# Two-layer block of four gated mixing branches with modulated normalisation

A Trainium2 kernel in Tile, and a series of changes to it. Each change is traced through the code, then its result is given.

The kernel carries 768 tokens, 512 of them in `x` and 256 in context, through two layers held on chip as the transposed pair `xT["h"]` and `xT["l"]`. `prologue` computes the first modulation, normalises the tokens and starts the first projection; in each layer `interleave` then alternates the branch work of `mixers` with the projections of `fill`, which also advances the modulation sums in `side`. `merge` gates and sums the four branches into `zs`, and `finish` multiplies `zs` by `w_out`, adds the residual and, in layer 0, leaves `next_x` calls that write the next layer's `xT`. Weights arrive by DMA in two halves, are split into high and low parts by ScalarE and VectorE, and enter the TensorE as three products per contraction step. Tile dependencies order the engines, and the `bufs` count of each tag limits how many tiles are live at once.

## The inputs

The reference program's inputs, by name, type and shape:

~~~text
x: float32 [1, 512, 1024]
c: float32 [1, 1024]
ctx: float32 [1, 256, 1024]
c_ctx: float32 [1024]
w_mod: float32 [2, 1024, 3072]
b_mod: float32 [2, 3072]
g_pre: float32 [2, 1024]
g_post: float32 [2, 1024]
w_in: float32 [2, 1024, 10768]
a_q_norm: float32 [2, 64]
a_k_norm: float32 [2, 64]
w_sink: float32 [2, 8]
sg_ln_g: float32 [2, 512]
sg_ln_b: float32 [2, 512]
sg_w: float32 [2, 4, 128, 128]
sg_b: float32 [2, 4, 128]
m_conv: float32 [2, 3, 1536]
m_b_i: float32 [2, 2, 4]
m_b_f: float32 [2, 2, 4]
m_norm: float32 [2, 512]
w_branch: float32 [2, 4, 512, 1024]
w_out: float32 [2, 1024, 1024]
~~~

## The kernel

This version passes the check below. Parts that the changes do not touch are left out, as marked.

~~~python
from contextlib import ExitStack
import numpy as np
import concourse.bass as bass
import concourse.tile as tile
from concourse import mybir
from concourse._compat import with_exitstack
F32 = mybir.dt.float32
F32R = mybir.dt.float32r
AF = mybir.ActivationFunctionType
ALU = mybir.AluOpType
AX = mybir.AxisListType
PSUM = bass.MemoryType.PSUM
DRAM = bass.MemoryType.DRAM
D = 1024
KT = 8
XT = 4
NT = 6
NTOK = 768
SEQ = 512
EPS = 1e-6
NEG = -1.0e30
UW = 2176
def _in_units():
    r = lambda a, n: list(range(a, a + n))
    units = {}
    units["a_kv"] = r(512, 256) + r(5632, 16)
# ... lines 27 to 45 left out
IN_UNITS = _in_units()
UNIT_POS = {n: i for i, n in enumerate([n for n in IN_UNITS if n != "a_kv"])}
MERGE0 = 6672
OFF = 250
NEXT_AT = (0,1)
PP_FROM = 3
RATIO = ((1.5, 1.3, 1.5), (1.2, 0.4, 1.5))
LAGS = ((1,1),(2,2))
LEAD = (4,6)
LAG = 26.0
SIDE_UNITS = ([(0, i) for i in range(8, 12)] + [(1, i) for i in range(8)], [(1, i) for i in range(8, 12)])
SIDE_FROM = (30, 10)
SIDE_RATE = (0.8, 0.6)
SIDE_K = 1
AFTER = {(0, 6): "g_v0", (0, 7): "g_v1", (2, 0): "g_u0", (2, 3): "g_u1"}
FILL_ORDER = (
    "w_kv w_q0 gate0_0 m0 m1 a_q1 m2 m3 m_o0 gate0_1 w_q1 t0_2 m4 gate1_0 t2_3 gate1_1 gate2_0 t3_3 t0_0 t2_0 gate2_1 t1_1 t1_0 gate3_0 m_o1 m5 t0_3 t1_3 t2_1 t0_1 t3_1 gate3_1 t1_2",
    "a_q1 m0 w_kv gate0_0 w_q0 m1 m2 g_v0 m3 w_q1 t1_1 m4 m_o0 gate0_1 t1_2 g_v1 t3_0 t0_2 m_o1 gate1_0 m5 t2_2 t0_3 g_u0 g_u1 gate1_1 t3_2 t2_0 gate2_0 gate2_1 t3_3 gate3_0 t3_1 gate3_1 t0_1 t1_3")
FIRST1 = (("x",1),("kv",4),("q",2),("kv",9),("w",1),("q",9))
FIRST0 = (("kv", 3), ("q", 3), ("kv", 9), ("w", 1), ("q", 9))
SPOTS = [{} if "g_v0" in f.split() else AFTER for f in FILL_ORDER]
GROUPS = (((4, 5, 0, 1), (2, 3)), ((0, 1), (2, 3)))
EARLY = [(l, int(n[1]), int(n[3])) for l in range(2) for n in FILL_ORDER[l].split() if n[0] == "t"]
WHOLE = [(l, b, j) for l in range(2) for b in range(4) for j in range(KT) if (l, b, j // 2) not in EARLY]
@with_exitstack
def tile_hybrid_block(ctx, tc, A, out):
    nc = tc.nc
    sy, act, dve, pool, pe = nc.sync, nc.scalar, nc.vector, nc.gpsimd, nc.tensor
    const = ctx.enter_context(tc.tile_pool(name="const", bufs=1))
    xtp = ctx.enter_context(tc.tile_pool(name="xt", bufs=1))
    wp = ctx.enter_context(tc.tile_pool(name="w", bufs=2))
    bigp = ctx.enter_context(tc.tile_pool(name="big", bufs=4))
    mp = ctx.enter_context(tc.tile_pool(name="m", bufs=8))
    vp = ctx.enter_context(tc.tile_pool(name="v", bufs=2))
    tp = ctx.enter_context(tc.tile_pool(name="t", bufs=2))
    yp = ctx.enter_context(tc.tile_pool(name="y", bufs=8))
    ps_s = ctx.enter_context(tc.tile_pool(name="ps_s", bufs=2, space=PSUM))
    ps_b = ctx.enter_context(tc.tile_pool(name="ps_b", bufs=1, space=PSUM))
    ps_d = ctx.enter_context(tc.tile_pool(name="ps_d", bufs=3, space=PSUM))
    dp = ctx.enter_context(tc.tile_pool(name="dram", bufs=1, space=DRAM))
    def S():
        return ps_s.tile([128, 1024], F32, tag="s", name="s")
    def B():
        return ps_b.tile([128, 512], F32, tag="b", name="b")
    def DB():
        return ps_d.tile([128, 512], F32, tag="d", name="d")
    def BIG(shape, dt=F32):
        return bigp.tile(shape, dt, tag="big", name="big")
    def M(n=768, dt=F32):
        return mp.tile([128, n], dt, tag="m", name="m")
    def V6(shape, dt=F32):
        return vp.tile(shape, dt, tag="v", name="v")
    def T1():
        return tp.tile([128, 256], F32, tag="t1", name="t1", bufs=7)
    def ST():
        return tp.tile([128, 512], F32, tag="st", name="st", bufs=3)
    def XS(p=128, n=256):
        return tp.tile([p, n], F32, tag="xs", name="xs", bufs=4)
    def YD(n):
        return yp.tile([128, n], F32, tag="yd", name="yd")
    def YX(n):
        return yp.tile([128, n], F32, tag="yx", name="yx", bufs=12)
    def G48(n=48):
        return yp.tile([128, n], F32, tag="g", name="g", bufs=3)
    def v3(ap, k):
        return ap.rearrange("p (k n) -> p k n", k=k)
    def bc(ap, shape):
        return ap.to_broadcast(shape)
    def rd(ap):
        return ap.bitcast(F32)
    def ctile(name, shape):
        return const.tile(shape, F32, tag=name, name=name)
    cT = const.tile([128, KT, 2], F32, tag="cT", name="cT")
    act.dma_start(out=cT, in_=A["c_both"])
    cth = const.tile([128, KT, 2], F32, tag="cth", name="cth")
# ... lines 121 to 126 left out
    ident_r = const.tile([128, 128], F32R, tag="ident", name="ident")
# ... lines 128 to 137 left out
    ones = const.tile([128, 128], F32, tag="ones", name="ones")
    dve.memset(ones, 1.0)
    mhalf = const.tile([128, 8], F32, tag="mhalf", name="mhalf")
    dve.memset(mhalf, -0.5)
    FIRST = ["a_kv", "a_q0"]
    FILL = [f.split() for f in FILL_ORDER]
    BRANCHES = (0, 1, 3, 2)
    stream = []
    for l in range(2):
        stream += [("in", l, n) for n in FIRST + FILL[l][:1]] + [None] * (len(FILL[l]) - 1)
        for bi, b in enumerate(BRANCHES):
            for j in range(KT):
                if (l, b, j // 2) not in EARLY:
                    stream.append(("br", l, b, j))
                elif j % 2 == 0:
                    stream.append(("bp", l, b, j // 2))
                if (bi, j) in SPOTS[l]:
                    stream.append(("in", l, SPOTS[l][bi, j]))
        stream += [("out", l, i) for _ in GROUPS[l] for i in range(4)]
    def src_of(d):
# ... lines 158 to 164 left out
            return A["w_br"][WHOLE.index(d[1:])], 1536
        if d[0] == "bp":
            return A["w_bp"][EARLY.index(d[1:])], 1024
        return A["w_out"][d[1], d[2]], 2048
    ready = {}
    state = {"next": 0}
    def start_load(i):
        src, n = src_of(stream[i])
        hn = n // 2
        def half(j):
            raw = wp.tile([128, UW // 2], F32, tag="wr", name="wr", bufs=3)
            ins = sy.dma_start(out=raw[:, :hn], in_=src[:, j * hn:(j + 1) * hn])
            if i == 1:
                last[:] = [ins.ins]
            return raw[:, :hn]
        raws = [half(j) for j in range(2)] if i < 2 else [None, None]
        def split(halves=(0, 1)):
            if 0 in halves:
                ready[i] = tuple(wp.tile([128, UW], F32R, tag=t, name=t) for t in ("wh", "wl"))
            wh, wl = ready[i]
            for j in halves:
                raw = raws[j] if i < 2 else half(j)
                sl = slice(j * hn, (j + 1) * hn)
                act.copy(wh[:, sl], raw)
                dve.tensor_sub(wl[:, sl], raw, rd(wh[:, sl]))
        return split
    def emit_load(i):
        start_load(i)()
    def take(d, ahead=1):
        i = state["next"]
        assert stream[i] == d, (stream[i], d)
        state["next"] = i + 1
        for j in range(i, i + 1 + ahead):
            if j < len(stream) and j not in ready and stream[j] is not None:
                emit_load(j)
        return ready[i]
    def mm(o, l, r, start, stop):
        pe.matmul(o, l, r, start=start, stop=stop)
    modc, sums = {}, {}
    gates = [dp.tile([2, D], F32, name=f"gates{l}") for l in range(2)]
    gate_g, gate_c = {}, {}
    def side(units):
        def load(l, i, half):
            raw = wp.tile([128, UW // 2], F32, tag="wr", name="wr", bufs=3)[:, :1024]
            sy.dma_start(out=raw, in_=A["w_mod"][l, i][:, half * 1024:half * 1024 + 1024])
            return v3(raw, 4)
        sums = None
        for l, i in units:
            ns = 2 if l == 0 or i < 8 else 1
            for half in range(2):
                raw = load(l, i, half)
                yield
                if half == 0:
                    if sums is not None:
                        side_sums(*sums)
                    acc = [T1() for _ in range(ns)]
                    sums = (l, i, acc)
                for k in range(4):
                    kk = 4 * half + k
                    for s in range(ns):
                        if kk == 0:
                            dve.tensor_scalar(acc[s], raw[:, k, :], cH[:, kk, s:s + 1], None, op0=ALU.mult)
                        else:
                            dve.scalar_tensor_tensor(out=acc[s], in0=raw[:, k, :], scalar=cH[:, kk, s:s + 1],
                                                     in1=acc[s], op0=ALU.mult, op1=ALU.add)
                    if k % SIDE_K == SIDE_K - 1 and k < 3:
                        yield
        yield
        side_sums(*sums)
    def side_sums(l, i, acc):
        ns = len(acc)
        pc = DB()
        for s in range(ns):
            for h in range(2):
                mm(pc[:, 2 * s + h:2 * s + h + 1], acc[s][:, h * 128:h * 128 + 128], ones[:, 0:1], True, True)
        if (l, i) in ((1, 0), (0, 8), (1, 8)):
            n = 16 if i == 0 else 8
            raw = const.tile([128, 2, n], F32, tag=f"sums{n}", name="sums", bufs=1)
            bcol = const.tile([128, n], F32, tag=f"bcol{n}", name="bcol", bufs=1)
            gcol = const.tile([128, 8], F32, tag="gcol", name="gcol", bufs=2)
            small(out=bcol, in_=A["b_col"][l][:, 0:16] if n == 16 else A["b_col"][l][:, 16:24])
            small(out=gcol, in_=A["g_pre"][l] if n == 16 else A["g_pcol"][l])
            sums[l, i // 8] = (raw, bcol, gcol)
        raw, bcol, gcol = sums[l, i // 8]
        c = 2 * i if i < 8 else 2 * i - 16
        act.copy(raw[:, :ns, c:c + 2], pc[:, :2 * ns].rearrange("p (s h) -> p s h", s=ns))
        if i == 7:
            dve.tensor_add(raw, raw, bc(bcol.rearrange("p (o n) -> p o n", o=1), [128, 2, 16]))
            mc = modc[l] = const.tile([128, KT, 4], F32, tag="modc", name="modc", bufs=2)
            rv = raw.rearrange("p s (j h) -> p j s h", h=2)
            dve.tensor_copy(mc[:, :, 2:4], rv[:, :, :, 0])
            dve.scalar_tensor_tensor(out=mc[:, :, 0:2], in0=rv[:, :, :, 1], scalar=1.0,
                                     in1=bc(gcol.rearrange("p (n o) -> p n o", o=1), [128, 8, 2]),
                                     op0=ALU.add, op1=ALU.mult)
        elif i == 11:
            raw = raw[:, :ns, :]
            for op, t in ((ALU.add, bcol), (ALU.mult, gcol)):
                dve.tensor_tensor(out=raw, in0=raw, in1=bc(t.rearrange("p (o n) -> p o n", o=1), [128, ns, 8]), op=op)
            pt = DB()
            pe.transpose(pt[:8 * ns, :128], raw.rearrange("p s n -> p (s n)"), ident)
            rows = T1()[:8 * ns, :128]
            act.copy(rows, pt[:8 * ns, :128])
            sy.dma_start(out=gates[l][:ns].rearrange("s (n c) -> (s n) c", n=8), in_=rows)
    def load_gates(l, i):
        if i % 2 == 0:
            g = gate_g[l, i // 2] = M(512)
            sy.dma_start(out=g, in_=bc(gates[l][0:1, i * 256:i * 256 + 512], [128, 512]))
        if l == 0:
            gate_c[i] = XS()
            sy.dma_start(out=gate_c[i], in_=bc(gates[l][1:2, i * 256:i * 256 + 256], [128, 256]))
    def rstd(r, ss, n, cnt, eps, post=1.0):
        dve.tensor_scalar(r, ss, 1.0 / cnt, eps, op0=ALU.mult, op1=ALU.add)
        pool.tensor_tensor(out=r, in0=r, in1=mhalf[:, :n], op=ALU.pow)
        if post != 1.0:
            dve.tensor_scalar(r, r, post, None, op0=ALU.mult)
        return r
    xT = {}
    def new_xT():
        xT["h"] = xtp.tile([128, KT, NTOK], F32R, tag="xh", name="xh")
        xT["l"] = xtp.tile([128, KT, NTOK], F32R, tag="xl", name="xl")
    def load_mod(i):
        src = A["w_mod"][0, i]
        parts = {2: ((wp, "wh", UW, 8),), 3: ((wp, "wl", UW, 8),), 4: ((vp, "v", 1536, 6), (mp, "m", 768, 2)),
                 5: ((vp, "v", 1536, 6), (mp, "m", 768, 2)),
                 6: ((mp, "m", 768, 3), (mp, "m", 768, 3), (mp, "m", 768, 2))}.get(i, ((bigp, "big", 3072, 8),))
        w = []
        for p, tag, size, n in parts:
            raw = p.tile([128, size], F32, tag=tag, name=tag)
# ... lines 293 to 297 left out
    def small(out, in_):
        with tc.issue_after(last[0]):
            sy.dma_start(out=out, in_=in_)
    def prologue():
        bcol = const.tile([128, 16], F32, tag="bcol16", name="bcol", bufs=1)
        gp = const.tile([128, KT], F32, tag="gpre", name="gpre")
        b1 = const.tile([128, KT], F32, tag="b1", name="b1")
        mc = modc[0] = const.tile([128, KT, 4], F32, tag="modc", name="modc", bufs=2)
# ... lines 306 to 312 left out
        def sums_of(j):
            ps = pm[j % len(pm)]
            for k in range(KT):
                q = 32 * (k % 4)
                mm(ps[q:q + 32, :256], cP[:, k, :], wm[j][k], k < 4, k >= 4)
        def rows_of(j):
            rows[j] = T1()
            act.copy(rows[j], pm[j % len(pm)][:, :256])
        def column(j):
            ps = pm[j % len(pm)]
            for h in range(2):
                mm(ps[:, 256 + 2 * h:258 + 2 * h], rows[j][:, h * 128:h * 128 + 128], sel, True, True)
            dve.tensor_scalar(mc[:, j, 2:4], ps[:, 256:258], bcol[:, 2 * j:2 * j + 1], None, op0=ALU.add)
            dve.tensor_scalar(mc[:, j, 0:2], ps[:, 258:260], b1[:, j:j + 1], gp[:, j:j + 1],
                              op0=ALU.add, op1=ALU.mult)
        def xa(t):
            return xx[t // 3][:, t % 3, :]
# ... lines 330 to 341 left out
        def back(t, ps):
            act.copy(xa(t)[:, 0:384], ps[:, 0:384])
            dve.tensor_copy(xa(t)[:, 384:1024], ps[:, 384:1024])
        def channels(j):
            tmp = M(768)
            js = slice(j * 128, j * 128 + 128)
            for c, o, n, v in ((0, 0, 3, xx[0][:, :, js]), (0, 3, 1, xx[1][:, 0:1, js]), (1, 4, 2, xx[1][:, 1:3, js])):
                act.activation(tmp[:, o * 128:(o + n) * 128].rearrange("p (t q) -> p t q", t=n), v, AF.Identity,
                               bias=mc[:, j, 2 + c:3 + c], scale=mc[:, j, c:c + 1])
            dve.tensor_copy(xT["h"][:, j, :], tmp)
            dve.tensor_sub(xT["l"][:, j, :], tmp, rd(xT["h"][:, j, :]))
        def warm(n):
            for _ in range(n):
                mm(pm[0][:, 272:512], ident, cP.rearrange("p k n -> p (k n)")[:, 16:256], True, True)
        with tc.manual_schedule(engines={mybir.EngineType.PE, mybir.EngineType.Activation, mybir.EngineType.DVE, mybir.EngineType.SP}):
            wm = [load_mod(0)]
            for i in range(2):
                xx.append(BIG([128, 3, D]))
                for t in range(3 * i, 3 * i + 3):
                    sy.dma_start(out=xa(t), in_=A["x"][t] if t < XT else A["ctx"][t - XT])
            split0 = start_load(0)
            wm += [load_mod(i) for i in range(1, 4)]
            pm += [B()]
            sums_of(0)
            done = []
            jk = V6([128, D])
            r = squares(0)
            wm += [load_mod(i) for i in range(4, KT)]
# ... lines 370 to 376 left out
                if t > 0:
                    back(t - 1, done[t - 1])
            column(0)
            warm(4)
            split0((0,))
            back(NT - 1, done[NT - 1])
            wh, wl = take(("in", 0, "a_kv"), 0)
            w = held["w"] = v3(wh[:, :8 * 272], 8), v3(wl[:, :8 * 272], 8)
            s2, s3 = S(), S()
            acc = [DB(), DB(), DB(), s2[:, 0:512], s2[:, 512:1024]]
            pm += [s3[:, 0:512], s3[:, 512:1024]]
            sums_of(1)
            channels(0)
            rows_of(1)
            warm(2)
            column(1)
            warm(4)
            split0((1,))
            for j in range(KT):
                if j + 1 < KT:
                    channels(j + 1)
                for i, (ps, t) in enumerate(zip(acc, TILES)):
                    if i == 2 and j + 2 < KT:
                        sums_of(j + 2)
                        rows_of(j + 2)
                    if i == 2 and j in (4, 6):
                        split1((j // 2 - 2,))
                    if i == 4 and j + 2 < KT:
                        column(j + 2)
                    tok_step(ps, w, 272, t, j)
        for ps, t in zip(acc, TILES):
            held[t] = ps
    TOK_US = 2.65
    def in_unit(l, name):
        n = 272 if name == "a_kv" else 256
        wh, wl = take(("in", l, name), 0 if name == "a_q0" else 1)
        return v3(wh[:, :8 * n], 8), v3(wl[:, :8 * n], 8)
    def tok_mm(w, n, t):
        ps = DB()
        for k in range(KT):
            tok_step(ps, w, n, t, k)
        return ps
# ... lines 419 to 425 left out
    SEGX, SEGC = slice(0, SEQ), slice(SEQ, NTOK)
    def seg_mm(wh, wl, mh, ml, nk, seg):
        ps = DB()
        n = seg.stop - seg.start
# ... lines 430 to 434 left out
    def xh_k(k):
        return xT["h"][:, k, :]
    def xl_k(k):
        return xT["l"][:, k, :]
# ... lines 439 to 442 left out
    def seg_us(seg, passes=24):
        return passes * 0.217 * (seg.stop - seg.start) / 512.0
    def rope_tables(g):
        tab = M(512).rearrange("p (s t d) -> p s t d", s=2, t=XT)
        gv = bc(g.rearrange("p (o d) -> p o d", o=1), [128, XT, 64])
        dve.tensor_mul(tab[:, 0], cosT, gv)
        dve.tensor_mul(tab[:, 1], sinT, gv)
        return tab[:, 0], tab[:, 1]
    def evacuate(ps, nh, g):
        n = nh * 64
        e, a = T1()[:, :n], T1()[:, :n]
        act.copy(e, ps[:, :n])
        r = None
        if g is not None:
            act.activation(a, ps[:, :n], AF.Square)
            ss = YD(4)[:, :nh]
            dve.tensor_reduce(out=ss, in_=a.rearrange("p (h d) -> p h d", h=nh), op=ALU.add, axis=AX.X)
            r = rstd(YD(4)[:, :nh], ss, nh, 64.0, EPS)
        return e, a, r
    def rotate(ear, nh, t, g, tabs, copies):
        e, a, r = ear
        shape = [128, nh, 64]
        ev, av = (z.rearrange("p (h d) -> p h d", h=nh) for z in (e, a))
        if r is not None:
            dve.tensor_mul(ev, ev, bc(r.rearrange("p (h o) -> p h o", o=1), shape))
        if t < XT:
            dve.tensor_mul(av, ev, bc(tabs[0][:, t:t + 1, :], shape))
            dve.tensor_mul(ev, ev, bc(tabs[1][:, t:t + 1, :], shape))
            dve.tensor_add(av[:, :, 0:32], av[:, :, 0:32], ev[:, :, 32:64])
            dve.tensor_add(av[:, :, 32:64], av[:, :, 32:64], ev[:, :, 0:32])
            ev, e = av, a
        elif g is not None:
            dve.tensor_mul(ev, ev, bc(g.rearrange("p (o d) -> p o d", o=1), shape))
        st = ST()
        sv = st.rearrange("p (h s d) -> p h s d", h=nh, s=2 * copies)
        f = e.rearrange("p (h o d) -> p h o d", h=nh, o=1).to_broadcast([128, nh, copies, 64])
        act.copy(sv[:, :, 0:copies, :].bitcast(F32R), f)
        dve.tensor_sub(sv[:, :, copies:, :].bitcast(F32R), f, sv[:, :, 0:copies, :])
        return st
    def turn(st, dst, mark, done):
        pt = DB().bitcast(F32R)
        for h in range(4):
            pe.transpose(pt[:, h * 128:(h + 1) * 128], st[:, h * 128:(h + 1) * 128].bitcast(F32R), ident_r)
        act.copy(dst, v3(pt, 4))
        if mark is not None:
            done.add(mark)
    stage2, stage3 = [], []
    def drain(n2, n3):
        while len(stage3) > n3:
            turn(*stage3.pop(0))
        while len(stage2) > n2:
            f, rest = stage2.pop(0)
            stage3.append((f(),) + rest)
    def idle_drain():
        drain(max(0, len(stage2) - 1), max(0, len(stage3) - 1))
    TILES = (4, 5, 0, 1, 2, 3)
    def q_unit(l, name, g, dst, nq, mark, done):
        w = in_unit(l, name)
        qT = BIG([128, 4, NTOK], F32R)
        dst.append(qT)
        tabs = rope_tables(g) if g is not None else (cosT, sinT)
        tiles = [t for t in TILES if t < nq]
        for t in tiles:
            ps = tok_mm(w, 256, t)
            drain(*LAGS[state.get("start", 0)])
            ear = evacuate(ps, 4, g)
            stage2.append((lambda ear=ear, t=t: rotate(ear, 4, t, g, tabs, 1),
                           (qT[:, :, t * 128:(t + 1) * 128], mark if t == tiles[-1] else None, done)))
            yield TOK_US + 0.44
    def kv_unit(l, name, g, kT, Vt, after=None):
        w = held.pop("w", None) or in_unit(l, name)
        tabs = rope_tables(g) if g is not None else (cosT, sinT)
        for t in TILES:
            ps = held.pop(t) if t in held else tok_mm(w, 272 if name == "a_kv" else 256, t)
            drain(*LAGS[state.get("start", 0)])
            pv = ps[:, 128:256].rearrange("p (h d) -> p h d", h=2)
            act.copy(Vt[:, t, :, 0:64], pv)
            dve.tensor_sub(Vt[:, t, :, 64:128], pv, rd(Vt[:, t, :, 0:64]))
            if after is not None:
                after(t, ps)
            ear = evacuate(ps, 2, g)
# ... lines 524 to 526 left out
    def gate_unit(l, b, i, sgd, segs):
        w = in_unit(l, f"gate{b}_{i}")
        for c in range(2):
            for seg in segs:
                ps = x_seg(w, c, seg)
                idle_drain()
                n = seg.stop - seg.start
                th = ST()
                act.activation(th[:, :n], ps, AF.Tanh, scale=0.5)
                dve.scalar_tensor_tensor(out=th[:, :n], in0=th[:, :n], scalar=1.0, in1=ps,
# ... lines 537 to 539 left out
    def early_unit(l, name, thd, segs):
        b, i = int(name[1]), int(name[3])
        wh, wl = take(("in", l, name))
        for c in range(2):
            mh, ml = (v3(w[:, c * 1024:c * 1024 + 1024], 8) for w in (wh, wl))
# ... lines 545 to 594 left out
    def spatial(l, ydram, nq, tails, res):
# ... lines 596 to 610 left out
        sgb = const.tile([128, 4], F32, tag="sgb", name="sgb")
        small(out=sgb, in_=A["sg_b"][l])
        V = BIG([128, NT, 512])
        vsum = const.tile([128, NT, 2], F32, tag="vsum", name="vsum")
# ... lines 615 to 672 left out
    def attend_scores(qT, kv, kT, hl, pair, mode, sc, sink, sums):
        is_x = pair[0] < XT
        Ps = []
        for t in pair:
# ... lines 677 to 712 left out
            P = M(n)
# ... lines 714 to 720 left out
        return Ps
    def attend_values(Ps, Vt, kv, pair, mode, yT, hl):
        is_x = pair[0] < XT
        if not is_x:
# ... lines 725 to 763 left out
    def attention(l, mode, b, ydram, rsd, res):
# ... lines 765 to 768 left out
        if mode == "W":
            sk = const.tile([128, 16], F32, tag="sink", name="sink")
# ... lines 771 to 802 left out
    KAPPA = 0.25 * 128.0 ** -0.5
    ORDER = ([4, 5, 0, 1, 2, 3], [5, 4, 3, 2, 1, 0])
    def gate_setup(l):
        G = const.tile([128, 2, 2, NT, 4], F32, tag="gates", name="gates")
        bia = const.tile([128, 16], F32, tag="gbias", name="gbias")
# ... lines 808 to 813 left out
    def gate_math(l, G):
# ... lines 815 to 827 left out
        bs = const.tile([128, 48], F32, tag="gb", name="gb")
        bl = const.tile([128, 48], F32, tag="gbl", name="gbl")
# ... lines 830 to 832 left out
        u = const.tile([128, 2, 32], F32, tag="gu", name="gu")
# ... lines 834 to 838 left out
        ca = const.tile([64, 128], F32, tag="gca", name="gca")
        cb = const.tile([64, 128], F32, tag="gcb", name="gcb")
# ... lines 841 to 859 left out
        uc = const.tile([128, 128], F32, tag="guc", name="guc")
# ... lines 861 to 863 left out
        MP = const.tile([128, 2, 32], F32, tag="gmp", name="gmp")
        ML = const.tile([128, 2, 24], F32, tag="gml", name="gml")
# ... lines 866 to 881 left out
        fl2 = const.tile([128, 48], F32, tag="gfl", name="gfl")
        act.activation(fl2, Mt, AF.Exp, scale=-1.0)
        dve.tensor_scalar(fl2, fl2, 2.0, None, op0=ALU.mult)
        wk = const.tile([128, 48], F32, tag="gwk", name="gwk")
# ... lines 886 to 889 left out
        aa = const.tile([128, 48], F32, tag="gaa", name="gaa")
# ... lines 891 to 898 left out
        nmd = dp.tile([2, 4, NT * 128], F32, name=f"nmd{l}")
# ... lines 900 to 903 left out
    def mlstm_prep(h, gm, zd, nq, res):
# ... lines 905 to 936 left out
        W, Q, KW = [], [], []
# ... lines 938 to 958 left out
    def mlstm_scan(l, h, gm, pre, omd, nq, ydram):
# ... lines 960 to 962 left out
        C = [None, None]
        for s in range(NT):
# ... lines 965 to 1002 left out
            C = Cn
# ... lines 1004 to 1020 left out
    def dense(l, ydram, sgd, thd, zd, omd, res, units):
        nq = NT if l == 0 else XT
        segs = [SEGX, SEGC] if l == 0 else [SEGX]
        for name in units:
            if name in ("a_kv", "w_kv"):
# ... lines 1026 to 1032 left out
                if name == "a_kv":
                    gq = const.tile([128, 64], F32, tag="gq", name="gq")
                    gk = const.tile([128, 64], F32, tag="gk", name="gk")
# ... lines 1036 to 1063 left out
            elif name[0] == "m":
                i = int(name[1])
                if i == 0:
                    taps = const.tile([128, 12, 3], F32, tag="taps", name="taps")
# ... lines 1068 to 1070 left out
    CHAINS = (("w_kv", "w_q0", "w_q1"), ("m_o0", "m_o1"), ("g_v0", "g_v1", "g_u0", "g_u1"), ("m0", "m1", "m2", "m3", "m4", "m5"))
    def needs(name):
        return int(name[:2] == "w_" or name == "g_v0"), int(name in ("w_kv", "g_v0"))
# ... lines 1074 to 1082 left out
    def fill(l, ydram, sgd, thd, zd, omd, res):
        left = list(FILL[l])
        cur = left.pop(0)
        n, due = 0, 0.0
        extra = side(SIDE_UNITS[l])
        while cur is not None:
            nxt = None
            if left:
                nxt = pick(left, cur, res)
                left.remove(nxt)
                stream[state["next"] + 1] = ("in", l, nxt)
            for r in dense(l, ydram, sgd, thd, zd, omd, res, [cur]):
                yield r
                if not isinstance(r, tuple):
                    due += SIDE_RATE[l] if n >= SIDE_FROM[l] else 0.0
                    n += 1
                    while due >= 1.0:
                        next(extra, None)
                        due -= 1.0
            cur = nxt
        for _ in extra:
            pass
    def mixers(l, ydram, rsd, zd, omd, res):
        nq = NT if l == 0 else XT
        yield from attention(l, "A", 0, ydram, rsd, res)
        res["phase"] = 1
        gm = yield from gate_math(l, res["G"])
        yield from attention(l, "W", 1, ydram, rsd, res)
        res["done"].add("W end")
        res["phase"] = 2
        pre = None
        for h in range(5):
            nxt = None
            if h < 4:
                yield ("need", ("M", h))
                nxt = mlstm_prep(h, gm, zd, nq, res)
            if h > 0:
                yield ("need", ("O", (h - 1) // 2))
            cur = mlstm_scan(l, h - 1, gm, pre, omd, nq, ydram) if h > 0 else None
            wait = None
            while cur is not None or nxt is not None:
                if cur is not None:
                    c = next(cur, None)
                    if c is None:
                        cur = None
                    else:
                        yield c
                if nxt is not None and (wait is None or fits(res, wait)):
                    wait = None
                    try:
                        c = next(nxt)
                        if isinstance(c, tuple):
                            wait = c
                        else:
                            yield c
                    except StopIteration as e:
                        pre, nxt = e.value, None
                elif nxt is not None and cur is None:
                    yield wait
            if h > 0:
                release(res, "big", 1 + h % 2)
    ROOM = {"big": 4, "v6": 2}
    def fits(res, c):
        if c[0] == "need":
            return c[1] in res["done"]
        return res[c[1]] + c[2] <= ROOM[c[1]]
    def release(res, what, n):
        res[what] -= n
        res["late"].append((res["clock"], what, n))
    def grab(res, what):
        res[what] += 1
        assert res[what] <= ROOM[what]
    def interleave(X, Dn, res, ratio):
        credit = 0.0
        held = None
        live = True
        def dstep():
            nonlocal held, live
            if held is not None:
                if not fits(res, held):
                    return None
                held = None
            for r in Dn:
                if isinstance(r, tuple):
                    if not fits(res, r):
                        held = r
                        return None
                    continue
                return r
            live = False
            return None
        while True:
            with tc.high_priority(OFF):
                c = next(X, None)
            if c is None:
                break
            if isinstance(c, tuple):
                while not fits(res, c):
                    r = dstep()
                    assert r is not None or fits(res, c), (c, held)
                    credit -= r or 0.0
                credit = max(credit, -8.0)
                continue
            credit += c * ratio[res["phase"]]
            res["clock"] += c
            while credit > 0 and live:
                r = dstep()
                if r is None:
                    break
                credit -= r
        while live:
            r = dstep()
            assert r is not None or not live, held
    def merge(l, ydram, rsd, sgd, thd):
# ... lines 1197 to 1204 left out
        rss = {}
        def gate_pair():
            return BIG([128, 4, NTOK], F32R), BIG([128, 4, NTOK], F32R)
        def load_rs(rs, b, k):
            for i in range(2):
                sy.dma_start(out=rs[64 * i:64 * i + 64, :n], in_=bc(rsd[b, 2 * k + i:2 * k + i + 1, :], [64, n]))
        def gated(b, k, pair):
            gh, gl = pair
            if b == BRANCHES[0] and k % 2 == 0:
                wide = V6([128, 2, NTOK])
                for i in range(2):
                    rss[k + i] = wide[:, i, :]
                    load_rs(wide[:, i, :], b, k + i)
            yt, sg = M(768), M(768)
            sy.dma_start(out=yt[:, :n], in_=ydram[b, k][:, :n])
            sy.dma_start(out=sg[:, :n], in_=sgd[b, k][:, :n])
            if b < 2:
                if b == BRANCHES[0]:
                    rs = rss[k]
                else:
                    rs = M(768)
                    load_rs(rs, b, k)
                dve.tensor_mul(sg[:, :n], sg[:, :n], rs[:, :n])
            dve.tensor_mul(yt[:, :n], yt[:, :n], sg[:, :n])
            act.copy(gh[:, k, :n], yt[:, :n])
            dve.tensor_sub(gl[:, k, :n], yt[:, :n], rd(gh[:, k, :n]))
        nxt = None
        for bi, b in enumerate(BRANCHES):
# ... lines 1233 to 1238 left out
            for j in range(KT):
# ... lines 1240 to 1270 left out
                else:
# ... lines 1272 to 1277 left out
                    dve.scalar_tensor_tensor(out=dst[:, :n], in0=th[:, :n], scalar=1.0, in1=ps[:, :n],
                                             op0=ALU.add, op1=ALU.mult)
                if bi > 0:
                    dve.tensor_add(z[:, :n], z[:, :n], th[:, :n])
                if bi == 3 and not want_c:
                    if j in (0, 3):
                        pt = BIG([128, 6, SEQ], F32R)
                        parts = [pt[:, i, :] for i in range(6)]
                    elif j == 6:
                        pt = V6([128, 3, SEQ], F32R)
                        parts = [pt[:, i, :] for i in range(3)]
                    elif j == 7:
                        parts.append(V6([128, 3, SEQ], F32R)[:, 0, :])
                    zs[j] = split_z(z, parts, n)
                elif bi == 3 and j < 6:
                    if j == 0:
                        pt = BIG([128, 4, NTOK], F32R)
                        parts = [pt[:, i, :] for i in range(4)]
                    elif j in (2, 4):
                        pt = V6([128, 2, NTOK], F32R)
                        parts = [pt[:, i, :] for i in range(2)]
                    elif j > 1:
                        parts = [M(768, F32R), M(768, F32R)]
                    zs[j] = split_z(z, parts, n)
                if bi == 3 and j >= 4:
                    load_gates(l, j - 4)
                if not want_c and bi < 3 and j >= PP_FROM and j < PP_FROM + 4:
                    if nxt is None:
                        nxt = gate_pair()
                    gated(BRANCHES[bi + 1], j - PP_FROM, nxt)
                if (bi, j) in SPOTS[l]:
                    while next(gating) is not None:
                        pass
                    done = SPOTS[l][bi, j] == "g_u1"
                elif done and tails:
                    tails.pop(0)()
        if want_c:
            pt = BIG([128, 4, NTOK], F32R)
            parts = [pt[:, i, :] for i in range(4)]
            for j in (6, 7):
                zs[j] = split_z(zb[j], parts, n)
        return zs
    def split_z(z, parts, n):
        h, lo = parts.pop(0), parts.pop(0)
        act.copy(h[:, :n], z[:, :n])
        dve.tensor_sub(lo[:, :n], z[:, :n], rd(h[:, :n]))
        return h, lo
    def finish(l, zs, xdram):
        OB = (DB, DB, DB, B)
        sst = const.tile([128, NT, 4], F32, tag="sst", name="sst")
        if l == 0:
            new_xT()
        obs, place = [], {}
        for i, t in enumerate(t for grp in GROUPS[l] for t in grp):
            place[t] = divmod(i, 3)
        late = []
        for grp in GROUPS[l]:
            for u in range(4):
                wh, wl = take(("out", l, u))
                wh, wl = v3(wh[:, :2048], 8), v3(wl[:, :2048], 8)
                us = slice(u * 256, u * 256 + 256)
                for t in grp:
                    ps = OB[state.setdefault("ob", 0) % len(OB)]()
                    state["ob"] += 1
                    ts = slice(t * 128, t * 128 + 128)
                    for k in range(KT):
                        h, lo = zs[k]
                        mm(ps[:, :256], h[:, ts], wh[:, k, :], k == 0, False)
                        mm(ps[:, :256], h[:, ts], wl[:, k, :], False, False)
                        mm(ps[:, :256], lo[:, ts], wh[:, k, :], False, k == KT - 1)
                    if late and u in NEXT_AT:
                        late.pop(0)()
                    if place[t][0] == len(obs):
                        obs.append(BIG([128, 3, D]))
                    o = obs[place[t][0]][:, place[t][1], :]
                    g = gate_c[u] if t >= XT else gate_g[l, u // 2][:, (u % 2) * 256:(u % 2) * 256 + 256]
                    dve.tensor_mul(o[:, us], ps[:, :256], g)
                    jk = T1()
                    act.activation(jk, ps[:, :256], AF.Square, accum_out=sst[:, t, u:u + 1])
                    if u == 3:
                        xn = finish_tile(l, t, o, sst, xdram)
                        if l == 0 and t % 2 == 0:
                            first = xn
                        elif l == 0:
                            late.append(lambda t=t, xns=(first, xn): next_x(t - 1, xns))
        return late
    def finish_tile(l, t, o, sst, xdram):
        s1 = YD(1)
        dve.reduce_sum(out=s1, in_=sst[:, t, :], axis=AX.X)
        r = rstd(YD(1), s1, 1, 1024.0, 16.0 * EPS)
        if l == 0:
            src = A["x"][t] if t < XT else A["ctx"][t - XT]
        else:
            src = xdram[t]
        si = 0 if t < XT else 1
        for h in range(2):
            hs = slice(h * 512, h * 512 + 512)
            x = ST()
            sy.dma_start(out=x, in_=src[:, hs])
            dve.scalar_tensor_tensor(out=o[:, hs], in0=o[:, hs], scalar=r[:, 0:1], in1=x, op0=ALU.mult, op1=ALU.add)
            if l == 1:
                sy.dma_start(out=out[t][:, hs], in_=o[:, hs])
        if l == 1:
            return None
        if t < XT:
            sy.dma_start(out=xdram[t], in_=o)
        ss = YD(1)
        act.activation(S(), o, AF.Square, accum_out=ss)
        r = rstd(YD(1), ss, 1, 1024.0, EPS)
        if si:
            dve.tensor_scalar(o, o, r[:, 0:1], None, op0=ALU.mult)
            return o[:, 0:512], o[:, 512:1024]
        xn = M(512), M(512)
        for h in range(2):
            dve.tensor_scalar(xn[h], o[:, h * 512:(h + 1) * 512], r[:, 0:1], None, op0=ALU.mult)
        return xn
    def next_x(t, xns):
# ... lines 1395 to 1397 left out
        for q in range(2):
# ... lines 1399 to 1402 left out
            for i, xn in enumerate(xns):
                tmp = xn[q]
                for j in range(2):
                    jj = 4 * q + 2 * i + j
                    act.activation(tmp[:, j * 256:j * 256 + 256], ps[:, (2 * i + j) * 256:(2 * i + j) * 256 + 256],
                                   AF.Identity, bias=mc[:, jj, 2 + si:3 + si], scale=mc[:, jj, si:si + 1])
                js = slice(4 * q + 2 * i, 4 * q + 2 * i + 2)
                hs = xT["h"][:, js, tsl]
                dve.tensor_copy(hs, v3(tmp, 2))
                dve.tensor_sub(xT["l"][:, js, tsl], v3(tmp, 2), rd(hs))
    xdram = dp.tile([XT, 128, D], F32, name="x1")
    prologue()
    for l in range(2):
        ydram = dp.tile([4, 4, 128, NTOK], F32, name=f"yd{l}")
        sgd = dp.tile([4, 4, 128, NTOK], F32, name=f"sg{l}")
        omd = dp.tile([4, 128, NTOK], F32, name=f"om{l}")
        zd = dp.tile([12, 128, NTOK], F32, name=f"z{l}")
        rsd = dp.tile([2, 8, NTOK if l == 0 else SEQ], F32, name=f"rs{l}")
        thd = dp.tile([4, KT, 128, NTOK], F32, name=f"th{l}")
        res = {"done": set(), "big": 0, "v6": 0, "clock": 0.0, "late": [], "phase": 0}
        ga, gb = (dense(l, ydram, sgd, thd, zd, omd, res, [n]) for n in FIRST)
        steps = FIRST0 if l == 0 else FIRST1
        state["start"] = l
        for g, n in steps:
            for _ in range(n):
                if g == "w":
                    emit_load(state["next"])
                elif g == "x":
                    drain(0, 1)
                    late.pop(0)()
                else:
                    g = {"kv": ga, "q": gb}.get(g, g)
                    while isinstance(next(g, None), tuple):
                        pass
        state["start"] = 0
        interleave(mixers(l, ydram, rsd, zd, omd, res), fill(l, ydram, sgd, thd, zd, omd, res), res, RATIO[l])
        late = finish(l, merge(l, ydram, rsd, sgd, thd), xdram)
_OUTS = [((4, 128, 1024), "float32")]
def _layout(I):
# ... lines 1442 to 1445 left out
    r["ctx"] = f("ctx").reshape(2, 128, D)
    both = np.stack([f("c").reshape(D), f("c_ctx").reshape(D)], axis=-1)
    r["c_both"] = c(both.reshape(KT, 128, 2).transpose(1, 0, 2))
    def tiles(w, k):
        return c(w.reshape(k, 128, w.shape[-1]).transpose(1, 0, 2)).reshape(128, -1)
    w_mod, b_mod = f("w_mod"), f("b_mod")
    order = []
    for j in range(8):
        order += list(range(128 * j, 128 * j + 128)) + list(range(1024 + 128 * j, 1024 + 128 * j + 128))
    order += list(range(2048, 3072))
    r["w_mod"] = np.stack([np.stack([tiles(w_mod[l][:, order[256 * i:256 * i + 256]], 8) for i in range(12)])
                           for l in range(2)])
# ... lines 1458 to 1506 left out
def kernel(**inputs):
# ... lines 1508 to 1511 left out
    for name, a in _layout(inputs).items():
        a = np.ascontiguousarray(a)
        arrays[f"in_{name}_dram"] = a
        aps[name] = nc.dram_tensor(f"in_{name}_dram", a.shape, mybir.dt.from_np(a.dtype), kind="ExternalInput").ap()
    shape, dtype = _OUTS[0]
    out = nc.dram_tensor("out_0_dram", shape, mybir.dt.from_np(np.dtype(dtype)), kind="ExternalOutput").ap()
# ... lines 1518 to 1522 left out
~~~

## The check

Each version is built for the chip and then run in the instruction-level simulator with its race detector on. The run must end, and the outputs must be finite and agree with the reference within bounds. A version can fail by a data race (a PSUM bank conflict among them), a semaphore race, a deadlock, NaN or inf, wrong values, a read of memory that it has not written, or a refusal by the build. The simulator fills memory that was never written with NaN and refuses most reads of bytes that still belong to an earlier tile. Tile gives a tile its slot at its first write; tiles of one tag take their slots in the order in which the code first writes them, while other ready work may be reordered; a deadlock over slots is found when the kernel is built.

## Change 1, to the kernel above

This one passes the check and is taken as given; some later changes start from it.

~~~diff
--- before.py
+++ after.py
@@ -48,9 +48,9 @@
 MERGE0 = 6672
 OFF = 250
 NEXT_AT = (0,1)
-PP_FROM = 3
+PP_FROM = 1
 RATIO = ((1.5, 1.3, 1.5), (1.2, 0.4, 1.5))
-LAGS = ((1,1),(2,2))
+LAGS = ((1,2),(2,2),(1,1))
 LEAD = (4,6)
 LAG = 26.0
 SIDE_UNITS = ([(0, i) for i in range(8, 12)] + [(1, i) for i in range(8)], [(1, i) for i in range(8, 12)])
@@ -216,7 +216,7 @@
                 yield
                 if half == 0:
                     if sums is not None:
-                        side_sums(*sums)
+                        yield from side_sums(*sums)
                     acc = [T1() for _ in range(ns)]
                     sums = (l, i, acc)
                 for k in range(4):
@@ -230,7 +230,7 @@
                     if k % SIDE_K == SIDE_K - 1 and k < 3:
                         yield
         yield
-        side_sums(*sums)
+        yield from side_sums(*sums)
     def side_sums(l, i, acc):
         ns = len(acc)
         pc = DB()
@@ -258,8 +258,13 @@
                                      op0=ALU.add, op1=ALU.mult)
         elif i == 11:
             raw = raw[:, :ns, :]
+            if l == 1:
+                yield
             for op, t in ((ALU.add, bcol), (ALU.mult, gcol)):
                 dve.tensor_tensor(out=raw, in0=raw, in1=bc(t.rearrange("p (o n) -> p o n", o=1), [128, ns, 8]), op=op)
+            if l == 1:
+                yield
+                yield
             pt = DB()
             pe.transpose(pt[:8 * ns, :128], raw.rearrange("p s n -> p (s n)"), ident)
             rows = T1()[:8 * ns, :128]
@@ -377,7 +382,6 @@
                 if t > 0:
                     back(t - 1, done[t - 1])
             column(0)
-            warm(4)
             split0((0,))
             back(NT - 1, done[NT - 1])
             wh, wl = take(("in", 0, "a_kv"), 0)
@@ -388,9 +392,7 @@
             sums_of(1)
             channels(0)
             rows_of(1)
-            warm(2)
             column(1)
-            warm(4)
             split0((1,))
             for j in range(KT):
                 if j + 1 < KT:
@@ -504,7 +506,7 @@
         tiles = [t for t in TILES if t < nq]
         for t in tiles:
             ps = tok_mm(w, 256, t)
-            drain(*LAGS[state.get("start", 0)])
+            drain(*LAGS[state["start"]])
             ear = evacuate(ps, 4, g)
             stage2.append((lambda ear=ear, t=t: rotate(ear, 4, t, g, tabs, 1),
                            (qT[:, :, t * 128:(t + 1) * 128], mark if t == tiles[-1] else None, done)))
@@ -514,7 +516,7 @@
         tabs = rope_tables(g) if g is not None else (cosT, sinT)
         for t in TILES:
             ps = held.pop(t) if t in held else tok_mm(w, 272 if name == "a_kv" else 256, t)
-            drain(*LAGS[state.get("start", 0)])
+            drain(*LAGS[state["start"]])
             pv = ps[:, 128:256].rearrange("p (h d) -> p h d", h=2)
             act.copy(Vt[:, t, :, 0:64], pv)
             dve.tensor_sub(Vt[:, t, :, 64:128], pv, rd(Vt[:, t, :, 0:64]))
@@ -1434,7 +1436,7 @@
                     g = {"kv": ga, "q": gb}.get(g, g)
                     while isinstance(next(g, None), tuple):
                         pass
-        state["start"] = 0
+        state["start"] = 2
         interleave(mixers(l, ydram, rsd, zd, omd, res), fill(l, ydram, sgd, thd, zd, omd, res), res, RATIO[l])
         late = finish(l, merge(l, ydram, rsd, sgd, thd), xdram)
 _OUTS = [((4, 128, 1024), "float32")]
~~~

## Change 2, on top of change 1

~~~diff
--- before.py
+++ after.py
@@ -61,7 +61,7 @@
 FILL_ORDER = (
     "w_kv w_q0 gate0_0 m0 m1 a_q1 m2 m3 m_o0 gate0_1 w_q1 t0_2 m4 gate1_0 t2_3 gate1_1 gate2_0 t3_3 t0_0 t2_0 gate2_1 t1_1 t1_0 gate3_0 m_o1 m5 t0_3 t1_3 t2_1 t0_1 t3_1 gate3_1 t1_2",
     "a_q1 m0 w_kv gate0_0 w_q0 m1 m2 g_v0 m3 w_q1 t1_1 m4 m_o0 gate0_1 t1_2 g_v1 t3_0 t0_2 m_o1 gate1_0 m5 t2_2 t0_3 g_u0 g_u1 gate1_1 t3_2 t2_0 gate2_0 gate2_1 t3_3 gate3_0 t3_1 gate3_1 t0_1 t1_3")
-FIRST1 = (("x",1),("kv",4),("q",2),("kv",9),("w",1),("q",9))
+FIRST1 = (("kv",4),("q",2),("x",1),("kv",9),("w",1),("q",9))
 FIRST0 = (("kv", 3), ("q", 3), ("kv", 9), ("w", 1), ("q", 9))
 SPOTS = [{} if "g_v0" in f.split() else AFTER for f in FILL_ORDER]
 GROUPS = (((4, 5, 0, 1), (2, 3)), ((0, 1), (2, 3)))
@@ -165,7 +165,8 @@
             return A["w_br"][WHOLE.index(d[1:])], 1536
         if d[0] == "bp":
             return A["w_bp"][EARLY.index(d[1:])], 1024
-        return A["w_out"][d[1], d[2]], 2048
+        c, kh = divmod(d[2], 2)
+        return [A["w_out"][d[1], 2 * c + j][:, kh * 1024:kh * 1024 + 1024] for j in range(2)], 2048
     ready = {}
     state = {"next": 0}
     def start_load(i):
@@ -173,7 +174,8 @@
         hn = n // 2
         def half(j):
             raw = wp.tile([128, UW // 2], F32, tag="wr", name="wr", bufs=3)
-            ins = sy.dma_start(out=raw[:, :hn], in_=src[:, j * hn:(j + 1) * hn])
+            part = src[j] if isinstance(src, list) else src[:, j * hn:(j + 1) * hn]
+            ins = sy.dma_start(out=raw[:, :hn], in_=part)
             if i == 1:
                 last[:] = [ins.ins]
             return raw[:, :hn]
@@ -382,6 +384,7 @@
                 if t > 0:
                     back(t - 1, done[t - 1])
             column(0)
+            warm(4)
             split0((0,))
             back(NT - 1, done[NT - 1])
             wh, wl = take(("in", 0, "a_kv"), 0)
@@ -392,7 +395,9 @@
             sums_of(1)
             channels(0)
             rows_of(1)
+            warm(2)
             column(1)
+            warm(4)
             split0((1,))
             for j in range(KT):
                 if j + 1 < KT:
@@ -1333,29 +1338,41 @@
         for i, t in enumerate(t for grp in GROUPS[l] for t in grp):
             place[t] = divmod(i, 3)
         late = []
+        def wide(ap):
+            return ap.rearrange("p (h n) -> p h n", h=2)
         for grp in GROUPS[l]:
             for u in range(4):
-                wh, wl = take(("out", l, u))
-                wh, wl = v3(wh[:, :2048], 8), v3(wl[:, :2048], 8)
-                us = slice(u * 256, u * 256 + 256)
+                c, kh = divmod(u, 2)
+                wh, wl = (w[:, :2048].rearrange("p (h k n) -> p k h n", h=2, k=4) for w in take(("out", l, u)))
+                us = slice(c * 512, c * 512 + 512)
+                if kh == 0:
+                    banks = {}
                 for t in grp:
-                    ps = OB[state.setdefault("ob", 0) % len(OB)]()
-                    state["ob"] += 1
+                    if kh == 0:
+                        banks[t] = OB[state.setdefault("ob", 0) % len(OB)]()
+                        state["ob"] += 1
+                    ps = banks[t]
                     ts = slice(t * 128, t * 128 + 128)
-                    for k in range(KT):
-                        h, lo = zs[k]
-                        mm(ps[:, :256], h[:, ts], wh[:, k, :], k == 0, False)
-                        mm(ps[:, :256], h[:, ts], wl[:, k, :], False, False)
-                        mm(ps[:, :256], lo[:, ts], wh[:, k, :], False, k == KT - 1)
+                    for k in range(4):
+                        h, lo = zs[4 * kh + k]
+                        mm(wide(ps), h[:, ts], wh[:, k], u % 2 == 0 and k == 0, False)
+                        mm(wide(ps), h[:, ts], wl[:, k], False, False)
+                        mm(wide(ps), lo[:, ts], wh[:, k], False, u % 2 == 1 and k == 3)
                     if late and u in NEXT_AT:
                         late.pop(0)()
+                    if kh == 0:
+                        continue
                     if place[t][0] == len(obs):
                         obs.append(BIG([128, 3, D]))
                     o = obs[place[t][0]][:, place[t][1], :]
-                    g = gate_c[u] if t >= XT else gate_g[l, u // 2][:, (u % 2) * 256:(u % 2) * 256 + 256]
-                    dve.tensor_mul(o[:, us], ps[:, :256], g)
-                    jk = T1()
-                    act.activation(jk, ps[:, :256], AF.Square, accum_out=sst[:, t, u:u + 1])
+                    if t < XT:
+                        dve.tensor_mul(o[:, us], ps, gate_g[l, c])
+                    else:
+                        for i in range(2):
+                            dve.tensor_mul(o[:, c * 512 + i * 256:c * 512 + i * 256 + 256],
+                                           ps[:, i * 256:i * 256 + 256], gate_c[2 * c + i])
+                    jk = ST()
+                    act.activation(jk, ps, AF.Square, accum_out=sst[:, t, c:c + 1])
                     if u == 3:
                         xn = finish_tile(l, t, o, sst, xdram)
                         if l == 0 and t % 2 == 0:
@@ -1365,7 +1382,7 @@
         return late
     def finish_tile(l, t, o, sst, xdram):
         s1 = YD(1)
-        dve.reduce_sum(out=s1, in_=sst[:, t, :], axis=AX.X)
+        dve.reduce_sum(out=s1, in_=sst[:, t, :2], axis=AX.X)
         r = rstd(YD(1), s1, 1, 1024.0, 16.0 * EPS)
         if l == 0:
             src = A["x"][t] if t < XT else A["ctx"][t - XT]
~~~

The change makes `finish` accumulate 512-column outputs over two half-contraction weight units, reloads `w_out` to match, moves the `x` step after six layer-1 steps, and restores `warm`. Two things are to be checked: whether each bank in `banks` keeps its partial sum untouched from `kh` 0 through `kh` 1, and whether the `xT` columns of tiles 2 and 3 are written before any step reads them.

`banks[t]` is taken only at `kh` 0. `OB` names three `d` slots and one `b`, each a [128, 512] fp32 tile of one 2 KiB bank, and a group has at most four tiles. Each bank gets 2 × 4 × 3 = 24 matmuls, and `u % 2 == 0 and k == 0` marks one start, covering all 512 columns. The PSUM page of the Trainium skill confines a start's clearing to its own bank, so another tile's start leaves these bits set. `next_x` reads PSUM up to column 1024, which only `S()` offers, and `finish_tile` writes `S()`. The partial sums stay untouched, and `reduce_sum` reads just the two `sst` columns written.

`late` receives the pairs (4, 5), (0, 1) and (2, 3). The second group's `u` 0 pops the first two, at `t` 2 and 3; the third is appended at its `u` 3. With one tile per step, `("kv",4)` covers tiles 4, 5, 0, 1 and `("q",2)` covers 0, 1. `("x",1)` then writes tiles 2 and 3 before either generator reaches them. Its `drain(0, 1)` can leave four `st` tiles for three slots; the fourth waits for a `turn` coded in the next steps, which needs the oldest `st` tile and a `d` slot but not the fourth.

Verdict: it passes the check.

Result: the version passed the check.

## Change 3, on top of change 2

~~~diff
--- before.py
+++ after.py
@@ -1358,7 +1358,7 @@
                         mm(wide(ps), h[:, ts], wh[:, k], u % 2 == 0 and k == 0, False)
                         mm(wide(ps), h[:, ts], wl[:, k], False, False)
                         mm(wide(ps), lo[:, ts], wh[:, k], False, u % 2 == 1 and k == 3)
-                    if late and u in NEXT_AT:
+                    if len(late) > 1:
                         late.pop(0)()
                     if kh == 0:
                         continue
~~~

The change replaces the condition for running a deferred `next_x` in `finish`, from a nonempty `late` and `u in NEXT_AT` to `len(late) > 1`. Two things are to be checked: whether every entry of `late` is called by `finish` or the `x` step of `FIRST1`, and whether each token tile's `xT` columns are written before the layer-1 `kv` and `q` steps read them.

In layer 0 `late` gains an entry when the odd tile of a pair ends at `u == 3`: (4, 5) and (0, 1) in the first group, (2, 3) in the second. In the second group at `u` 0, `t` 2, the length is 2 and (4, 5) is popped. With one entry left the condition is false for every later trip. Appending (2, 3) makes two again, but the loops are over. `finish` returns two entries and `("x",1)` pops one, so (2, 3) is never called and tiles 2 and 3 are never written.

That fault is met second. `new_xT()` puts layer 1's `xh` into the one `xh` slot of `xtp`, and `finish` has written only the columns of tiles 4 and 5. `FIRST1` opens with `("kv",4)`, and in `TILES` the third step is tile 0. Its matmuls are coded ahead of the `x` step that writes tiles 0 and 1, so they read `xh` bytes that still belong to layer 0's tile. A chip would multiply stale layer-0 values.

Verdict: it reads memory that it has not written, or goes out of bounds.

Result: the version read memory that it had not written, or went out of bounds.

~~~text
RuntimeError: Attempt to read data for sbuf tensor xh_12511 (id: 1544) accessed memory that's potentially conflicting with
  - xh_128 (line 290, id: 22)
~~~

## Change 4, on top of change 2

~~~diff
--- before.py
+++ after.py
@@ -61,7 +61,7 @@
 FILL_ORDER = (
     "w_kv w_q0 gate0_0 m0 m1 a_q1 m2 m3 m_o0 gate0_1 w_q1 t0_2 m4 gate1_0 t2_3 gate1_1 gate2_0 t3_3 t0_0 t2_0 gate2_1 t1_1 t1_0 gate3_0 m_o1 m5 t0_3 t1_3 t2_1 t0_1 t3_1 gate3_1 t1_2",
     "a_q1 m0 w_kv gate0_0 w_q0 m1 m2 g_v0 m3 w_q1 t1_1 m4 m_o0 gate0_1 t1_2 g_v1 t3_0 t0_2 m_o1 gate1_0 m5 t2_2 t0_3 g_u0 g_u1 gate1_1 t3_2 t2_0 gate2_0 gate2_1 t3_3 gate3_0 t3_1 gate3_1 t0_1 t1_3")
-FIRST1 = (("kv",4),("q",2),("x",1),("kv",9),("w",1),("q",9))
+FIRST1 = (("x",1),("kv",4),("q",2),("kv",9),("w",1),("q",9))
 FIRST0 = (("kv", 3), ("q", 3), ("kv", 9), ("w", 1), ("q", 9))
 SPOTS = [{} if "g_v0" in f.split() else AFTER for f in FILL_ORDER]
 GROUPS = (((4, 5, 0, 1), (2, 3)), ((0, 1), (2, 3)))
~~~

The change moves the `x` step of `FIRST1` back to the front, ahead of the first `kv` and `q` steps of layer 1. Two things are to be checked: whether `late` holds exactly the one `next_x` call that step pops, and whether the slots `next_x` takes there can be freed by work that does not wait on later steps.

`late` gains one entry per pair, at `u == 3` of the odd tile. During the first group's `u` 0 and 1 it is empty; that group then appends (4, 5) and (0, 1). The second group's `u` 0 pops (4, 5) at `t` 2 and (0, 1) at `t` 3. Tile 3 appends (2, 3) at `u` 3, and no `u` of `NEXT_AT` follows. One entry is returned, `("x",1)` pops it, and all six tiles' columns are written ahead of the first `kv` step.

`next_x` indexes `ps` up to column 1024, so it is an `S()` tile; the earlier takers of those two slots in `finish` are the `Square` outputs of `finish_tile` and two `next_x` calls. Its `tmp` is `xn[q]`, already an `m` tile. Tiles 0 to 3 need 2 × 4 = 8 `m` slots of eight, six of which the tiles of `zs[3]`, `zs[5]` and `gate_g` give up after the last matmuls and multiplies of `finish`. None of that work waits on a layer-1 step, so the call ends without any later step.

Verdict: it passes the check.

Result: the version passed the check.

## Change 5, to the kernel above

~~~diff
--- before.py
+++ after.py
@@ -1422,7 +1422,6 @@
         res = {"done": set(), "big": 0, "v6": 0, "clock": 0.0, "late": [], "phase": 0}
         ga, gb = (dense(l, ydram, sgd, thd, zd, omd, res, [n]) for n in FIRST)
         steps = FIRST0 if l == 0 else FIRST1
-        state["start"] = l
         for g, n in steps:
             for _ in range(n):
                 if g == "w":
@@ -1434,7 +1433,6 @@
                     g = {"kv": ga, "q": gb}.get(g, g)
                     while isinstance(next(g, None), tuple):
                         pass
-        state["start"] = 0
         interleave(mixers(l, ydram, rsd, zd, omd, res), fill(l, ydram, sgd, thd, zd, omd, res), res, RATIO[l])
         late = finish(l, merge(l, ydram, rsd, sgd, thd), xdram)
 _OUTS = [((4, 128, 1024), "float32")]
~~~

The change deletes both assignments to `state["start"]`, so `state.get("start", 0)` picks the first `LAGS` pair in every unit, the opening steps of layer 1 included. Two things are to be checked: whether the `st`, `t1` and `d` tiles taken under that pair find freed slots in code order, and whether every entry of `stage2` and `stage3` is still turned before its result is read.

With `"start"` never set, every `drain(*LAGS[state.get("start", 0)])` is `drain(1, 1)`. `stage3` is first turned down to one entry, then `stage2` is cut to one, each popped entry making one `ST()`. At most 1 + 1 = 2 `st` tiles wait for `turn`, out of three slots, where the pair (2, 2) let 2 + 1 = 3 wait. `stage2` then holds two entries with an `e` and an `a` each, four of the seven `t1` slots. A tile's `ps` and one `pt` are two of the three `d` slots; `pt` is read by the `act.copy` in the same `turn`, and `ps` by `evacuate` right after. Every tag finds its slots.

Both stages are lists popped from the front, so a smaller pair moves entries sooner and drops none. What the opening leaves stays in the same lists, and the next `q_unit`, `kv_unit` or `gate_unit` of `fill` drains it. A staged entry's mark enters `done` only inside `turn`, after the copy into `dst` is coded, and `fits` holds each `need` until the mark is there.

Verdict: it passes the check.

Result: the version passed the check.

## Change 6, on top of change 2

~~~diff
--- before.py
+++ after.py
@@ -61,7 +61,7 @@
 FILL_ORDER = (
     "w_kv w_q0 gate0_0 m0 m1 a_q1 m2 m3 m_o0 gate0_1 w_q1 t0_2 m4 gate1_0 t2_3 gate1_1 gate2_0 t3_3 t0_0 t2_0 gate2_1 t1_1 t1_0 gate3_0 m_o1 m5 t0_3 t1_3 t2_1 t0_1 t3_1 gate3_1 t1_2",
     "a_q1 m0 w_kv gate0_0 w_q0 m1 m2 g_v0 m3 w_q1 t1_1 m4 m_o0 gate0_1 t1_2 g_v1 t3_0 t0_2 m_o1 gate1_0 m5 t2_2 t0_3 g_u0 g_u1 gate1_1 t3_2 t2_0 gate2_0 gate2_1 t3_3 gate3_0 t3_1 gate3_1 t0_1 t1_3")
-FIRST1 = (("kv",4),("q",2),("x",1),("kv",9),("w",1),("q",9))
+FIRST1 = (("x",1),("kv",4),("q",2),("kv",9),("w",1),("q",9))
 FIRST0 = (("kv", 3), ("q", 3), ("kv", 9), ("w", 1), ("q", 9))
 SPOTS = [{} if "g_v0" in f.split() else AFTER for f in FILL_ORDER]
 GROUPS = (((4, 5, 0, 1), (2, 3)), ((0, 1), (2, 3)))
@@ -165,8 +165,7 @@
             return A["w_br"][WHOLE.index(d[1:])], 1536
         if d[0] == "bp":
             return A["w_bp"][EARLY.index(d[1:])], 1024
-        c, kh = divmod(d[2], 2)
-        return [A["w_out"][d[1], 2 * c + j][:, kh * 1024:kh * 1024 + 1024] for j in range(2)], 2048
+        return A["w_out"][d[1], d[2]], 2048
     ready = {}
     state = {"next": 0}
     def start_load(i):
~~~

The change puts the `x` step first in `FIRST1` again and makes `src_of` return one whole `w_out` unit, leaving the matmuls of `finish` as they are. Two things are to be checked: whether the `xT` columns of tiles 2 and 3 are written before layer 1 reads them, and whether the order of elements loaded into `wh` and `wl` is the `(h k n)` order `finish` reads.

`late` is returned by `finish` with the one entry (2, 3): the second group pops the other two at `u` 0. `("x",1)` now stands first, so the columns of tiles 2 and 3 are written ahead of every layer-1 step. This place holds.

`src_of` now returns unit `u` whole, and `half(j)` copies columns `j * 1024` onward, so block b of `wh`, 256 wide, is contraction slice b of column group `u`: eight slices of one group. `finish` reads the same 2048 columns as `"p (h k n) -> p k h n"`, with `h=2, k=4`. For `u` = 2c + kh, `wh[:, k]` puts slice 4h + k of group 2c + kh under output half h, and multiplies it by `zs[4 * kh + k]`. The product wanted is slice 4kh + k of group 2c + h. They agree only where h equals kh.

Each output half therefore sums one correct half of the contraction and one that pairs `zs` with another slice of another column group. Shapes and sizes are unchanged, so the build accepts it; the output is finite and wrong.

Verdict: it gives wrong values.

Result: the version gave wrong values.

~~~text
output 0 (1, 512, 1024): relative error 9.339e-01 (under 2e-2 is asked for); farthest at (0, 283, 910): 7.794919490814209 for -9.78151798248291
~~~

## Change 7, on top of change 1

~~~diff
--- before.py
+++ after.py
@@ -382,6 +382,7 @@
                 if t > 0:
                     back(t - 1, done[t - 1])
             column(0)
+            warm(4)
             split0((0,))
             back(NT - 1, done[NT - 1])
             wh, wl = take(("in", 0, "a_kv"), 0)
@@ -392,7 +393,9 @@
             sums_of(1)
             channels(0)
             rows_of(1)
+            warm(2)
             column(1)
+            warm(4)
             split0((1,))
             for j in range(KT):
                 if j + 1 < KT:
@@ -1303,21 +1306,16 @@
                     zs[j] = split_z(z, parts, n)
                 if bi == 3 and j >= 4:
                     load_gates(l, j - 4)
-                if not want_c and bi < 3 and j >= PP_FROM and j < PP_FROM + 4:
-                    if nxt is None:
-                        nxt = gate_pair()
-                    gated(BRANCHES[bi + 1], j - PP_FROM, nxt)
                 if (bi, j) in SPOTS[l]:
                     while next(gating) is not None:
                         pass
                     done = SPOTS[l][bi, j] == "g_u1"
                 elif done and tails:
                     tails.pop(0)()
-        if want_c:
-            pt = BIG([128, 4, NTOK], F32R)
-            parts = [pt[:, i, :] for i in range(4)]
-            for j in (6, 7):
-                zs[j] = split_z(zb[j], parts, n)
+        pt = BIG([128, 4, NTOK], F32R)
+        parts = [pt[:, i, :] for i in range(4)]
+        for j in (6, 7):
+            zs[j] = split_z(zb[j], parts, n)
         return zs
     def split_z(z, parts, n):
         h, lo = parts.pop(0), parts.pop(0)
~~~

The change restores the `warm` calls, removes the early `gated` calls from the `j` loop of `merge`, and runs the closing `split_z` of `zb[6]` and `zb[7]` in both layers. Two things are to be checked: whether each branch still gets a filled gate pair when `nxt` stays `None`, and whether `zb[6]` and `zb[7]` hold valid sums and a `big` slot is free in layer 1.

Layer 0, where `want_c` bars the early calls, already goes through the branch loop with `nxt` at `None`, so the pairs are filled. `split_z` only reads its `z`, so the sums in `zb[6]` and `zb[7]` stay.

The `big` count breaks. In layer 1 `bi == 3` takes one tile at `j` 0 and one at `j` 3 for `zs[0]` to `zs[5]`, and the closing lines now take a third. `finish` wants two `obs`: five against four. `obs[0]` gets the last slot. Tile 3 has `place` (1, 0), so its `tensor_mul` at `u` 0 waits.

Its `Square` reads the same bank and follows the multiply, since the Trainium skill's PSUM page makes two engines' reads there a collision. Its `jk` must precede later `jk` tiles of `t1`, so tile 2's `Square` at `u` 1 and 2 waits too. Those three banks fill `d`; tile 3 at `u` 1 holds `b`. Tile 3 at `u` 2 gets no bank, the remaining matmuls on `zs` never run, tile 2 never gets through `finish_tile`, and no `big` slot is released.

Verdict: it deadlocks.

Result: the version deadlocked.

~~~text
DeadlockException: Deadlock detected!
Tile big_22203 (needed by I-22204, InstTensorTensor from kernel.py::1354) is waiting for a slot of tag 'big' (without tag= or offset=, a tile's tag is its name) of pool 'big' (bufs=4); all of that tag's slots are held by big_21550, big_21678, big_21843, big_21884.
Tile st_22417 (needed by I-22418, InstDMACopy from kernel.py::1376) is waiting for a slot of tag 'st' (without tag= or offset=, a tile's tag is its name) of pool 't' (bufs=3); all of that tag's slots are held by st_22372, st_22376, st_22413.
Tile d_22311 (needed by I-22312, InstMatmult from kernel.py::202) is waiting for a slot of tag 'd' (without tag= or offset=, a tile's tag is its name) of pool 'ps_d' (bufs=3); all of that tag's slots are held by d_22178, d_22217, d_22283.
[cut]
~~~

## Change 8, to the kernel above

~~~diff
--- before.py
+++ after.py
@@ -377,7 +377,6 @@
                 if t > 0:
                     back(t - 1, done[t - 1])
             column(0)
-            warm(4)
             split0((0,))
             back(NT - 1, done[NT - 1])
             wh, wl = take(("in", 0, "a_kv"), 0)
@@ -388,9 +387,7 @@
             sums_of(1)
             channels(0)
             rows_of(1)
-            warm(2)
             column(1)
-            warm(4)
             split0((1,))
             for j in range(KT):
                 if j + 1 < KT:
~~~

The change deletes the three `warm` calls in `prologue`, which issue matmuls into columns 272 to 511 of `pm[0]`. Two things are to be checked: whether no later instruction reads what `warm` wrote there or relies on the accumulate bits it cleared, and whether the manually scheduled instructions around `column` and `split0` stay correctly ordered without those matmuls.

`warm` writes `pm[0][:, 272:512]`. The printed readers of the `pm` banks are `rows_of`, columns 0 to 255, and `column`, columns 256 to 259, so those 240 columns have no reader there. `sums_of` opens its own groups: `k < 4` gives each of the four 32-partition quadrants a start, and `k` 4 to 7 add to the same quadrants with no other matmul coded between. The matmuls of `column` pass `True, True`, so they overwrite. No sum depends on bits that `warm` cleared.

`column(0)` and `column(1)` feed their `dve.tensor_scalar` reads from their own matmuls, through the tile they share. `split0` issues `act.copy` and `dve.tensor_sub` on `wh` and `wl`, and nothing on the TensorE. After `column(0)`, `pm[0]` is next written by `sums_of(3)`, since `pm` then has three banks and 3 % 3 is 0; that write is ordered after the reads of `column(0)` in the same bank. The deleted matmuls produced nothing that another instruction waits for, so every remaining dependency has both its ends.

Verdict: it passes the check.

Result: the version passed the check.
